# A change to a kernel

A Trainium2 kernel in raw Bass. Each change is traced through the code before it is run; then its result is given, and at the end why.

## The inputs

From the reference program:

~~~python
D_MODEL = 1024
BATCH = 1
SEQ = 256
DEPTH = 2
CTX_LEN = 256
GRID_W = 64
N_MOD = 6
CONV_DIM = 512
CONV_K = 31
MLA_HEADS = 8
Q_LORA = 384
KV_LORA = 256
QK_NOPE = 64
QK_ROPE = 32
V_HEAD = 64
QK_HEAD = QK_NOPE + QK_ROPE
AXIS_PAIRS = QK_ROPE // 4
ROPE_THETA = 10000.0
SOFTMAX_SCALE = 1.0 / math.sqrt(QK_HEAD)
Q_BLOCK = 128
GMLP_DIM = 512
GMLP_GROUPS = 8
GMLP_GROUP_DIM = GMLP_DIM // GMLP_GROUPS
CHUNK = 128
N_BRANCH = 3
COL_Q = 2 * CONV_DIM
COL_KV = COL_Q + Q_LORA
COL_KR = COL_KV + KV_LORA
COL_GM = COL_KR + QK_ROPE
COL_GATE = COL_GM + 2 * GMLP_DIM
IN_DIM = COL_GATE + N_BRANCH * D_MODEL
D_FF = 2816
N_EXPERTS = 8
TOP_K = 2
D_FF_EXPERT = 3584
MOE_BLOCK = 128
N_DENSE_LAYERS = (DEPTH + 1) // 2
N_MOE_LAYERS = DEPTH // 2
RMS_EPS = 1e-6
LN_EPS = 1e-5
kernel_name = "hybrid_conv_mla_gmlp_moe_dit"
~~~

The reference program's inputs, by name, type and shape:

~~~text
x: float32 [1, 256, 1024]
c: float32 [1, 1024]
ctx: float32 [1, 256, 1024]
c_ctx: float32 [1024]
w_mod: float32 [2, 1024, 6144]
b_mod: float32 [2, 6144]
norm_g: float32 [2, 4, 1024]
w_in: float32 [2, 1024, 5792]
b_gate: float32 [2, 3072]
conv_dw: float32 [2, 31, 512]
conv_db: float32 [2, 512]
conv_ln_g: float32 [2, 512]
conv_ln_b: float32 [2, 512]
w_conv_out: float32 [2, 512, 1024]
q_norm_g: float32 [2, 384]
w_uq: float32 [2, 384, 768]
kv_norm_g: float32 [2, 256]
w_ukv: float32 [2, 256, 1024]
w_attn_out: float32 [2, 512, 1024]
gmlp_ln_g: float32 [2, 512]
gmlp_ln_b: float32 [2, 512]
w_spatial: float32 [2, 8, 128, 128]
b_spatial: float32 [2, 8, 128]
w_gmlp_out: float32 [2, 512, 1024]
w_out: float32 [2, 1024, 1024]
ffn_w13: float32 [1, 1024, 5632]
ffn_w2: float32 [1, 2816, 1024]
router_w: float32 [1, 1024, 8]
moe_w13: float32 [1, 8, 1024, 7168]
moe_w2: float32 [1, 8, 3584, 1024]
~~~

## The kernel

This version passes the check below. Parts that the changes do not touch are left out, as marked.

~~~python
from contextlib import ExitStack
import numpy as np
import concourse.bass as bass
from concourse import mybir
F32 = mybir.dt.float32
F32R = mybir.dt.float32r
I32 = mybir.dt.int32
U32 = mybir.dt.uint32
ACT = mybir.ActivationFunctionType
ALU = mybir.AluOpType
AX = mybir.AxisListType
P = 128
D = 1024
KD = D // P
LAT = 256
TOK = 512
LAYERS = 2
# ... lines 18 to 31 left out
CH = 1024
RAW = 4
# ... lines 34 to 44 left out
NPAR = 0
# ... lines 46 to 49 left out
HN = FFE // 8
# ... lines 51 to 62 left out
EN = 12 * QUARTERS
ERAW = 6
# ... lines 65 to 81 stand in the diff
        for i in range(4):
            for s in ("cg", "ca"):
# ... lines 84 to 96 left out
        for f in range(8):
            for key, fed in [(("gate", L, f, b), [("gate", L, f, b)]) for b in range(3)] + [
# ... lines 99 to 106 stand in the diff
        if L == 0:
            k0 = 0
            for g, n in enumerate(FF_GROUPS):
                for k in range(k0, k0 + n):
# ... lines 111 to 121 stand in the diff
    return ({c: i for i, c in enumerate(chunks)}, {a: i for i, a in enumerate(accs)},
            {a: i for i, a in enumerate(parts)})
CHUNK, ACC, PART = plan()
# ... lines 125 to 131 left out
    def next(self, s, k=1):
        self.n[s] = self.n.get(s, 0) + k
        return self.n[s]
def build(nc, A, out):
    with ExitStack() as ctx:
        at = [16512]
        def place(name, shape, dt, where=None):
            size = 4 * int(np.prod(shape[1:]))
            if where is None:
                where = at[0]
                at[0] += (size + 31) // 32 * 32
            return nc.alloc_sbuf_tensor_at(name, shape, dt, offset=where)
        def sem(name):
            return ctx.enter_context(nc.semaphore(name))
        hres = place("hres", [P, KD, TOK], F32)
        par = [place(f"par{L}", [P, NPAR], F32) for L in range(LAYERS)]
# ... lines 148 to 154 stand in the diff
        rstd = place("rstd", [P, TOK], F32)
        rdiag = rstd[:, 0:2 * P].rearrange("p (t q) -> p t q", t=2)
# ... lines 157 to 161 left out
        negmax = place("negmax", [P, 2], F32)
# ... lines 163 to 170 stand in the diff
        wlo = [place(f"wlo{i}", [P, CH], F32R) for i in range(SPLIT)]
        ah = place("ah", [P, KD, TOK], F32R)
        al = place("al", [P, KD, TOK], F32R)
        u0 = at[0]
# ... lines 175 to 179 left out
        gm0 = at[0]
        gmh = place("gmh", [P, 4, TOK], F32R)
        gml = place("gml", [P, 4, TOK], F32R)
        at[0] = gm0
        cnh = place("cnh", [P, 5, TOK], F32R)
# ... lines 185 to 195 stand in the diff
        krt = place("krt", [P, 2, TOK], F32, w1 + 24576)
        kT = place("kT", [QK_HEAD, HEADS, TOK], F32, w1)
# ... lines 198 to 204 left out
        vtok = place("vtok", [P, 4, CONV], F32, w1 + 16384)
        sq4 = place("sq4", [P, 4, TOK], F32, w1 + 24576)
# ... lines 207 to 220 stand in the diff
        e_ftok = at[0]
# ... lines 222 to 243 left out
        before = [place(f"before{i}", [P, 16], F32) for i in range(2)]
        assert at[0] <= r0 + 4 * 4 * HN
        at[0] = r0
# ... lines 247 to 252 left out
        S = place("S", [P, 2, SLOTS], F32)
# ... lines 254 to 257 left out
        ids_f = place("ids_f", [P, BLOCKS], F32)
# ... lines 259 to 265 stand in the diff
        STAT, MISC = ps[2], ps[3]
        sc_bank = ps[4:6]
# ... lines 268 to 273 stand in the diff
        w_hi = sem("w_hi")
        w_lo = sem("w_lo")
        chunk_used = sem("chunk_used")
        part = sem("part")
# ... lines 278 to 284 stand in the diff
        mean_psum = sem("mean_psum")
        sumsq_psum = sem("sumsq_psum")
        ysq_used = sem("ysq_used")
        std_ready = sem("std_ready")
        rdiag_ready = sem("rdiag_ready")
        norm_t = sem("norm_t")
        x_hi = sem("x_hi")
# ... lines 292 to 342 left out
        def p_(L, name, i=0, n=1):
            c = PCOL[name] + i
            return par[L][:, c:c + n]
        def streams(n):
# ... lines 347 to 358 stand in the diff
            return (0, TOK) if t < 2 else (LAT, TOK)
# ... lines 360 to 385 stand in the diff
                        sp.dma_start(bsp[:], A["bsp"][L]).then_inc(layer_landed, 16)
            sp.wait_ge(chunk_used, total)
            sp.dma_start(iota[:], A["iota"]).then_inc(const_landed, 16)
            sp.dma_start(U[:], A["upper"]).then_inc(const_landed, 16)
            sp.dma_start(rw[:], A["rw"]).then_inc(const_landed, 16)
# ... lines 391 to 408 left out
            sp.wait_ge(e_lo, n_iter * EN + (EPRE + ERAW))
            for half in range(2):
                sp.wait_ge(fin_ready, KD // 2 * (half + 1))
# ... lines 412 to 417 stand in the diff
            def mm3(dst, wh, wl, xh, xl, first, last):
# ... lines 419 to 421 left out
            def weights(key):
                c = CHUNK[key]
                pe.wait_ge(w_lo, c + 1)
                return whi[c % SPLIT], wlo[c % SPLIT]
            def bank(key):
                a = ACC[key]
                if a >= 2:
                    pe.wait_ge(acc_free[a % 2], a // 2)
                return acc_bank[a % 2]
# ... lines 431 to 440 left out
            def stat_bank():
                if n.n.get(sumsq_psum):
                    pe.wait_ge(std_ready, n.n[sumsq_psum])
            def sum_squares(nk, src, ntok):
                stat_bank()
                for k in range(nk):
                    pe.wait_ge(sq_ready, n.next(sq_ready))
# ... lines 448 to 498 stand in the diff
                for t in ("kv1", "kr"):
# ... lines 500 to 555 left out
                def values(u):
# ... lines 557 to 562 left out
                    for i in range(nk):
                        mm = pe.matmul(o_bank[u % 2][64 * h:64 * h + 64, 0:P],
                                       V[:, lo // P + i, (2 * j + h) * VH:(2 * j + h + 1) * VH],
# ... lines 566 to 571 stand in the diff
                    if 2 <= s <= len(units) + 1:
# ... lines 573 to 584 stand in the diff
                        mm.then_inc(mean_psum, 1)
# ... lines 586 to 611 left out
                xl_seen += 8
# ... lines 613 to 634 stand in the diff
                    column_tile(("out", L, f), mh, ml, KD, nq, wait_x=xw if f == 0 else None)
                    if f == 1:
                        stat_bank()
                    if f >= 1:
                        pe.wait_ge(sq_ready, n.next(sq_ready))
                        pe.matmul(STAT[:, 0:nq], ones[:], ysq[:, (f - 1) % 2, 0:nq], start=(f == 1), stop=False,
                                  skip_group_check=True).then_inc(ysq_used, 1)
                pe.wait_ge(sq_ready, n.next(sq_ready))
# ... lines 643 to 649 stand in the diff
                    k0 = 0
# ... lines 651 to 664 stand in the diff
                                pe.wait_ge(sq_ready, n.next(sq_ready))
                                pe.matmul(STAT[:], ones[:], fh[:, (f - 1) % 2, :], start=(f == 1), stop=False,
                                          skip_group_check=True).then_inc(ysq_used, 1)
# ... lines 668 to 781 left out
        def _(act):
            n = Counts()
            hi_done = [0]
            def round_to(c_last):
                while hi_done[0] <= min(c_last, len(CHUNK) - 1):
                    c = hi_done[0]
                    act.wait_ge(raw_landed[c % RAW], 16 * (c // RAW + 1))
                    if c >= SPLIT:
                        act.wait_ge(chunk_used, c - SPLIT + 1)
                    nc.scalar.copy(whi[c % SPLIT][:], raw[c % RAW][:]).then_inc(w_hi, 1)
                    hi_done[0] += 1
            def chain(ins):
                ins.then_inc(act_chain, 1)
                act.wait_ge(act_chain, n.next(act_chain))
            def await_acc(key, chunk=None):
                round_to(CHUNK[chunk or key] + 2)
                act.wait_ge(chunk_used, CHUNK[chunk or key] + 1)
                return acc_bank[ACC[key] % 2], acc_free[ACC[key] % 2]
# ... lines 800 to 803 left out
            def root(ntok, inv_n, which):
# ... lines 805 to 812 stand in the diff
                                             bias=modT[:, s, 24 * which + k:24 * which + k + 1]).then_inc(x_hi, 1)
# ... lines 814 to 851 stand in the diff
                    act.wait_ge(free, ACC[(name, L)] // 2 + 1)
                    nc.scalar.activation(sq5[:, t, 0:ntok], c32[:, t, 0:ntok], ACT.Square).then_inc(sq_ready, 1)
# ... lines 854 to 884 left out
                for t in range(4):
                    key = ("uv", L, t)
                    b, free = await_part(key, ("uv", L)) if t < 3 else await_acc(key, ("uv", L))
# ... lines 888 to 894 stand in the diff
                            for hh_ in range(2):
                                key = ("uq", L, j, hh_)
                                b, free = (await_acc if hh_ else await_part)(key, ("uq", L, j))
# ... lines 898 to 922 left out
                    if s >= 3:
                        u = s - 3
                        j, h, t = units[u]
                        act.wait_ge(o_psum, base_u + u + 1)
                        nc.scalar.copy(oh[64 * h:64 * h + 64, j, t * P:(t + 1) * P],
                                       o_bank[u % 2][64 * h:64 * h + 64, 0:P]).then_inc(x_hi, 1)
                for i in range(4):
                    b, free = await_acc(("gv", L, i))
                    nc.scalar.activation(vT[:, i, 0:nq], b[:, 0:nq], ACT.Gelu_apprx_tanh).then_inc(free, 1)
                for i in range(4):
                    b, free = await_acc(("gu", L, i))
# ... lines 934 to 953 left out
                for i in range(4):
                    act.wait_ge(sp_done, 4 * L + i + 1)
                    nc.scalar.copy(gmh[:, i, 0:nq], uT[:, i, 0:nq]).then_inc(x_hi, 1)
                for f in range(8):
                    for b_ in range(3):
# ... lines 959 to 966 stand in the diff
                            for i in range(4):
                                act.wait_ge(norm_t, n.next(norm_t))
                                nc.scalar.activation(vT[:, i, 0:nq], cacc[:, i, 0:nq], ACT.Silu,
                                                     bias=p_(L, "conv_ln_b", i),
# ... lines 971 to 979 stand in the diff
                for f in range(8):
                    b, free = await_acc(("out", L, f))
                    nc.scalar.copy(y16[:, f, 0:nq], b[:, 0:nq]).then_inc(free, 1)
# ... lines 983 to 988 left out
                for k in range(KD):
                    act.wait_ge(res_ready, n.next(res_ready))
# ... lines 991 to 996 stand in the diff
                        for i in range(ng):
                            k = k0 + i
                            b, free = await_acc(("fa", k))
# ... lines 1000 to 1013 stand in the diff
                                    act.wait_ge(ysq_used, n.next(ysq_used))
                                nc.scalar.activation(fh[:, f % 2, :], y16[:, f, :], ACT.Square).then_inc(sq_ready, 1)
# ... lines 1016 to 1093 left out
        def _(dve):
# ... lines 1095 to 1097 left out
            def rest_to(c_last):
                while lo_done[0] <= min(c_last, len(CHUNK) - 1):
                    c = lo_done[0]
                    dve.wait_ge(w_hi, c + 1)
                    dve.tensor_tensor(wlo[c % SPLIT][:], raw[c % RAW][:], whi[c % SPLIT][:].bitcast(F32),
                                      ALU.subtract).then_inc(w_lo, 1)
                    lo_done[0] += 1
            def chain(ins):
                ins.then_inc(dve_chain, 1)
                dve.wait_ge(dve_chain, n.next(dve_chain))
            def await_acc(key, chunk=None):
                rest_to(CHUNK[chunk or key] + 2)
                dve.wait_ge(chunk_used, CHUNK[chunk or key] + 1)
                return acc_bank[ACC[key] % 2], acc_free[ACC[key] % 2]
# ... lines 1112 to 1115 left out
            def invert(ntok):
                dve.wait_ge(std_ready, n.next(std_ready))
                chain(dve.reciprocal(rstd[:, 0:ntok], std[:, 0:ntok]))
# ... lines 1119 to 1127 stand in the diff
                                                     modc[:, 2 * which, s, k:k + 1], rstd[:, lo:hi],
                                                     ALU.mult, ALU.mult).then_inc(norm_t, 1)
                    if k and dst_l is not None:
                        for i, (lo, hi, s) in enumerate(sts):
                            dve.wait_ge(x_hi, n.next(x_hi))
                            ins = dve.scalar_tensor_tensor(
                                dst_l[:, k - 1, lo:hi], t16[:, k - 1, lo:hi],
                                modT[:, s, 24 * which + k - 1:24 * which + k],
                                dst_h[:, k - 1, lo:hi].bitcast(F32), ALU.add, ALU.subtract)
                            if i == len(sts) - 1:
                                ins.then_inc(x_lo, 1)
# ... lines 1139 to 1148 left out
            def taps(count):
                for _ in range(count):
# ... lines 1151 to 1160 left out
                    if t == 0:
                        ins = dve.tensor_scalar(acc, src, w, p_(L, "conv_db", i), ALU.mult, ALU.add)
                    else:
                        dve.wait_ge(tap_done[i], (TAPS - 1) * L + t)
# ... lines 1165 to 1175 stand in the diff
                        if lo <= scale.start < hi:
                            chain(dve.scalar_tensor_tensor(modc[:, 2 * w, s, :], modT[:, s, scale], 1.0,
                                                           p_(L, "norm_g", 16 * w, 8), ALU.add, ALU.mult))
# ... lines 1179 to 1205 stand in the diff
                dve.tensor_tensor(krt[64:96, 0, 0:LAT], krt[64:96, 0, 0:LAT], krt[64:96, 1, 0:LAT],
                                  ALU.add).then_inc(free, 1)
# ... lines 1208 to 1237 left out
                for s in range(len(units) + 4):
# ... lines 1239 to 1264 left out
                    if s >= 4:
                        u = s - 4
                        j, h, t = units[u]
                        dve.wait_ge(x_hi, n.next(x_hi))
                        rows = slice(64 * h, 64 * h + 64)
                        dve.tensor_tensor(ol[rows, j, t * P:(t + 1) * P], o_bank[u % 2][rows, 0:P],
# ... lines 1271 to 1276 stand in the diff
                def centre(x):
                    chain(dve.tensor_scalar(rstd[:, 0:nq], STAT[:, 0:nq], 1.0 / CONV, None, ALU.mult))
                    for i in range(4):
                        dve.tensor_tensor(x[:, i, 0:nq], x[:, i, 0:nq], rstd[:, 0:nq], ALU.subtract).then_inc(sub_ready, 1)
# ... lines 1281 to 1314 left out
                for f in range(8):
# ... lines 1316 to 1331 left out
                    dve.tensor_tensor(m0, m0, gsig[:, 2, 0:nq], ALU.add).then_inc(norm_t, 1)
# ... lines 1333 to 1345 stand in the diff
                            k = k0 + i
                            rest_to(CHUNK[("fa", k)] + 2)
                            b, free = await_acc(("fg", k))
# ... lines 1349 to 1504 left out
def tiles(w):
    k, n = w.shape[0] // P, w.shape[1]
    w = w.reshape(k, P, n).transpose(1, 0, 2).reshape(P, k * n)
    if k * n < CH:
        w = np.concatenate([w, w[:, :CH - k * n]], axis=1)
    return w
def dense_chunk(a, key):
# ... lines 1512 to 1520 stand in the diff
        kr = w_in[L, :, COL_KR:COL_KR + 32]
        return tiles(np.concatenate([kr, kr, kr, kr[:, SWAP]], axis=1))
    if kind in ("ca", "cg", "gu", "gv"):
        c = {"ca": 0, "cg": CONV, "gu": COL_GM, "gv": COL_GM + CONV}[kind] + key[2] * P
        return tiles(w_in[L, :, c:c + P])
    if kind in ("uk", "uv"):
# ... lines 1527 to 1541 left out
    if kind in ("fa", "fg"):
# ... lines 1543 to 1550 left out
    for c, (kind, q, half, p) in enumerate(ECHUNKS):
# ... lines 1552 to 1557 left out
    row, col = (t // 64).astype(np.float32), (t % 64).astype(np.float32)
# ... lines 1559 to 1564 left out
def kernel(**inputs):
# ... lines 1566 to 1569 left out
    arrays = {
# ... lines 1571 to 1575 left out
        "ident": np.eye(P, dtype=np.float32),
# ... lines 1577 to 1583 stand in the diff
            LAYERS, 4, P, P).transpose(0, 2, 1, 3),
# ... lines 1585 to 1590 left out
    A = {k: nc.dram_tensor(f"in_{k}", v.shape, F32, kind="ExternalInput").ap() for k, v in arrays.items()}
# ... lines 1592 to 1595 left out
~~~

## The check

Each version is built for the chip and then run in the instruction-level simulator with its race detector on. The run must end, and the outputs must be finite and agree with the reference within bounds. A version can fail by a data race, a semaphore race, a deadlock, NaN or inf, wrong values, a read of memory that it has not written, or a refusal by the build. The simulator fills memory that was never written with NaN and refuses most reads of bytes that still belong to an earlier tile. The race detector takes semaphore waits and drains, with what follows from them, as order. Queue order serves between TensorE's matmuls and transposes, except in the row-tile case below; on another engine it does not order a compute instruction's write after an earlier compute instruction's read, whatever the distance. It also counts as data races, when nothing orders them, two engines on one PSUM bank and 32-partition quadrant, reads included; two matmuls from different row tiles of one tiling mode into one bank and quadrant; and two Pool instructions in which different Q7 cores both read or both write the same 16 partitions, the cores being counted from each operand's start partition. A wait on an engine's compute instruction covers its earlier compute instructions. Most reads of SBUF or PSUM bytes last written under another tensor's name are refused, padding included.

## Change 1, to the kernel above

~~~diff
--- before.py
+++ after.py
@@ -65,17 +65,15 @@
 ESPLIT = 6
 BLOCKS_MIN, BLOCKS_MAX = 4, 11
 BLOCKS = BLOCKS_MAX + 1
-MOD_FIRST = (4, 0)
+VECS = 6
+MOD_START = 2 * KD
+MOD_A = 3
+MOD_B = 8
+MODS = [(L, g, k) for L in range(LAYERS) for g in range(VECS) for k in range(KD)]
+MOD_COL = 256
 def plan():
     chunks, accs = [], []
-    between = {L: [("mod", L, n, kp) for n in range(MOD_FIRST[L], 12) for kp in range(4)] for L in range(LAYERS)}
-    def mod_between(L):
-        if between[L]:
-            chunks.append(between[L].pop(0))
     for L in range(LAYERS):
-        for n in range(MOD_FIRST[L]):
-            chunks += [("mod", L, n, kp) for kp in range(4)]
-            accs.append(("mod", L, n))
         for t in ("kv0", "kv1", "kr", "q0", "q1", "q2"):
             chunks.append((t, L))
             accs.append((t, L))
@@ -99,8 +97,6 @@
                     (("br", L, f), [("br", L, f, 0), ("br", L, f, 1)]), (("brg", L, f), [("br", L, f, 2)])]:
                 chunks.append(key)
                 accs += fed
-                if L == 0 and f:
-                    mod_between(0)
         for f in range(8):
             chunks.append(("out", L, f))
             accs.append(("out", L, f))
@@ -111,11 +107,9 @@
                     for s in ("fa", "fg"):
                         chunks.append((s, k))
                         accs.append((s, k))
-                        mod_between(1)
                 for f in range(8):
                     chunks.append(("f2", g, f))
                     accs.append(("f2", g, f))
-                    mod_between(1)
                 k0 += n
     parts = [a for a in accs if (a[0] in ("uk", "uv") and a[2] < 3) or (a[0] == "uq" and a[3] == 0)
              or (a[0] == "br" and a[3] == 0)]
@@ -148,7 +142,7 @@
         ident = place("ident", [P, P], F32)
         ones = place("ones", [P, P], F32)
         rope = place("rope", [P, LAT], F32)
-        sel2 = place("sel2", [4, 2], F32)
+        sel8 = place("sel8", [P, 8], F32)
         modT = place("modT", [P, 2, 48], F32)
         modc = place("modc", [P, 4, 2, 8], F32)
         eps = place("eps", [P, 2], F32)
@@ -163,8 +157,10 @@
         rsum = place("rsum", [P, 2], F32)
         rinv = place("rinv", [P, 2], F32)
         rowmax = place("rowmax", [P, 2], F32)
-        cs32 = place("cs32", [P, KD, 2], F32)
-        c4 = place("c4", [P, KD, 4], F32R)
+        moe_base = at[0]
+        cst = place("cst", [P, KD, 32], F32)
+        cs32 = place("cs32", [P, KD, 2], F32, at[0] + 1024)
+        modrow = [place(f"modrow{i}", [P, 256], F32) for i in range(2)]
         base = at[0]
         raw = [place(f"raw{i}", [P, CH], F32) for i in range(RAW)]
         whi = [place(f"whi{i}", [P, CH], F32R) for i in range(SPLIT)]
@@ -185,11 +181,13 @@
         cnl = place("cnl", [P, 5, TOK], F32R)
         w0 = at[0]
         t16 = place("t16", [P, KD, TOK], F32, w0)
-        modrow = [place(f"modrow{i}", [4, 512], F32, u0 + 20480 + 2048 * i) for i in range(2)]
-        modrow_g = [place(f"modrow_g{i}", [4, 512], F32, w0 + 34816 + 2048 * i) for i in range(2)]
+        mod_s = ([place(f"mod_s{i}", [P, CH], F32, u0 + 4096 * i) for i in range(13)]
+                 + [place(f"mod_s{i}", [P, CH], F32, w0 + 16384 + 4096 * (i - 13)) for i in range(13, MOD_START)])
+        mod_b = [place(f"mod_b{i}", [P, CH], F32, u0 + 20480 + 4096 * i) for i in range(MOD_B)]
         UPW = 4 * 2 * (LAT + 2 * PAD) * 4
         up = place("up", [P, 4, 2, LAT + 2 * PAD], F32, w0)
         w1 = w0 + (UPW + 31) // 32 * 32
+        mod_a = [place(f"mod_a{i}", [P, CH], F32, w) for i, w in enumerate((u0, u0 + 4096, w1 + 37888))]
         c32 = place("c32", [P, 5, TOK], F32, w1)
         sq5 = place("sq5", [P, 5, TOK], F32, w1 + 10240)
         csig = place("csig", [P, 2, TOK], F32, w1 + 20480)
@@ -207,14 +205,14 @@
         mh = place("mh", [P, KD, TOK], F32R, w0)
         ml = place("ml", [P, KD, TOK], F32R, w0 + 16384)
         gsig = place("gsig", [P, 3, TOK], F32, w1 + 32768)
-        msum = place("msum", [P, 2, TOK], F32, w1 + 38912)
+        msum = place("msum", [P, 2, TOK], F32, gm0 + 16384)
         y16 = place("y16", [P, KD, TOK], F32, u0)
         ysq = place("ysq", [P, 2, TOK], F32, u0 + 16384)
         hh = place("hh", [P, KD, TOK], F32R, w0)
         hl = place("hl", [P, KD, TOK], F32R, w0 + 16384)
         fsil = place("fsil", [P, 2, TOK], F32, w0 + 32768)
         fh = place("fh", [P, 2, TOK], F32, w0 + 36864)
-        at[0] = base
+        at[0] = moe_base
         eraw = [place(f"eraw{i}", [P, ECH], F32) for i in range(ERAW)]
         ehi = [place(f"ehi{i}", [P, ECH], F32R) for i in range(ESPLIT)]
         elo = [place(f"elo{i}", [P, ECH], F32R) for i in range(ESPLIT)]
@@ -259,7 +257,7 @@
         ids_i = place("ids_i", [P, BLOCKS], I32)
         niter_i = place("niter_i", [P, 1], I32)
         assert at[0] <= nc.sbuf_usable_end, at[0]
-        fT = place("fT", [P, KD, LAT], F32, base)
+        fT = place("fT", [P, KD, LAT], F32, moe_base)
         msq = place("msq", [P, D], F32, e_ftok)
         ps = [ctx.enter_context(nc.psum_tensor(f"bank{i}", [P, 512], F32)) for i in range(8)]
         acc_bank = ps[0:2]
@@ -268,6 +266,8 @@
         TB = ps[6]
         o_bank = (ps[7], ps[3])
         const_landed = sem("const_landed")
+        ones_landed = sem("ones_landed")
+        par_landed = sem("par_landed")
         xt_landed = sem("xt_landed")
         layer_landed = sem("layer_landed")
         raw_landed = [sem(f"raw_landed{i}") for i in range(RAW)]
@@ -278,7 +278,13 @@
         acc_free = [sem("acc_free0"), sem("acc_free1")]
         act_chain = sem("act_chain")
         dve_chain = sem("dve_chain")
+        c_landed = sem("c_landed")
         c_ready = sem("c_ready")
+        mods_landed = [sem(f"mods_landed{i}") for i in range(MOD_START)]
+        moda_landed = [sem(f"moda_landed{i}") for i in range(MOD_A)]
+        modb_landed = [sem(f"modb_landed{i}") for i in range(MOD_B)]
+        mod_used = sem("mod_used")
+        mod_taken = sem("mod_taken")
         modcol_done = sem("modcol_done")
         mod_rows = sem("mod_rows")
         sq_ready = sem("sq_ready")
@@ -347,12 +353,10 @@
             return [(0, LAT, 0)] + ([(LAT, TOK, 1)] if n == TOK else [])
         def live(L):
             return TOK if L < LAYERS - 1 else LAT
-        def row_buffer(L, g):
-            return (modrow_g if L == 0 and g >= MOD_FIRST[0] else modrow)[g % 2]
-        def rows_between():
-            rows = [(L, g) for L in range(LAYERS) for g in range(MOD_FIRST[L], 12)]
-            return {L: [(g, kp, rows.index((L, g))) for M, g in rows if M == L for kp in range(4)]
-                    for L in range(LAYERS)}
+        def mod_bank(v):
+            return (STAT if 2 <= v < VECS else sc_bank[v % 2])[:, 0:256]
+        def column_bank(v):
+            return STAT if 2 <= v < VECS else MISC
         UNITS = {L: [(j, h, t) for j in range(4) for h in range(2) for t in range(live(L) // P)]
                  for L in range(LAYERS)}
         def keys_of(t):
@@ -360,26 +364,29 @@
         def taken(eng, key):
             a = ACC[key]
             eng.wait_ge(acc_free[a % 2], a // 2 + 1)
-        n_const = 7
+        n_const = 2
         block = ctx.enter_context(nc.Block())
         @block.sync
         def _(sp):
-            sp.dma_start(cs32[:], A["cvec"]).then_inc(const_landed, 16)
-            sp.dma_start(ident[:], A["ident"]).then_inc(const_landed, 16)
-            sp.dma_start(ones[:], A["ones"]).then_inc(const_landed, 16)
-            sp.dma_start(rope[:], A["rope"]).then_inc(const_landed, 16)
-            sp.dma_start(sel2[:], A["sel2"]).then_inc(const_landed, 16)
-            for L in range(LAYERS):
-                sp.dma_start(par[L][:], A["par"][L]).then_inc(const_landed, 16)
+            sp.dma_start(cs32[:], A["cvec"]).then_inc(c_landed, 16)
+            sp.dma_start(sel8[:], A["sel8"]).then_inc(c_landed, 16)
+            sp.dma_start(hres[:], A["xT"]).then_inc(xt_landed, 16)
+            sp.dma_start(ones[:], A["ones"]).then_inc(ones_landed, 16)
+            for i in range(MOD_START):
+                sp.dma_start(mod_s[i][:], A["mod"][i]).then_inc(mods_landed[i], 16)
+                if i == KD:
+                    for L in range(LAYERS):
+                        sp.dma_start(par[L][:], A["par"][L]).then_inc(par_landed, 16)
             total = len(CHUNK)
             for c in range(total):
                 if c >= RAW:
                     sp.wait_ge(w_lo, c - RAW + 1)
                 sp.dma_start(raw[c % RAW][:], A["dense"][c]).then_inc(raw_landed[c % RAW], 16)
-                if c == RAW:
-                    sp.dma_start(hres[:], A["xT"]).then_inc(xt_landed, 16)
+                if c == RAW - 1:
+                    sp.dma_start(ident[:], A["ident"]).then_inc(const_landed, 16)
+                    sp.dma_start(rope[:], A["rope"]).then_inc(const_landed, 16)
                 for L in range(LAYERS):
-                    if c == CHUNK[("mod", L, 2, 0)]:
+                    if c == CHUNK[("q0", L)]:
                         if L:
                             sp.wait_ge(sp_done, 4 * L)
                         sp.dma_start(wsT[:], A["wsT"][L]).then_inc(layer_landed, 16)
@@ -412,6 +419,18 @@
                 ks = slice(KD // 2 * half, KD // 2 * (half + 1))
                 sp.dma_start(out[:, ks, :], hres[:, ks, 0:LAT]).then_inc(out_landed, 16)
             sp.wait_ge(out_landed, 32)
+        @block.gpsimd
+        def _(pool):
+            for i in range((VECS - 2) * KD):
+                pool.wait_ge(mod_used, MOD_START + max(i - MOD_A + 1, 0))
+                pool.dma_start(mod_a[i % MOD_A][:], A["mod"][MOD_START + i]).then_inc(moda_landed[i % MOD_A], 16)
+            pool.wait_ge(chunk_used, CHUNK[("brg", 0, 7)] + 1)
+            for i in range(VECS * KD):
+                if i == MOD_B - 1:
+                    pool.wait_ge(chunk_used, CHUNK[("out", 0, 0)] + 1)
+                if i >= MOD_B:
+                    pool.wait_ge(mod_used, VECS * KD + i - MOD_B + 1)
+                pool.dma_start(mod_b[i % MOD_B][:], A["mod"][VECS * KD + i]).then_inc(modb_landed[i % MOD_B], 16)
         @block.tensor
         def _(pe):
             n = Counts()
@@ -448,51 +467,61 @@
                     mm = pe.matmul(STAT[:, 0:ntok], ones[:], src(k), start=(k == 0), stop=(k == nk - 1))
                 mm.then_inc(sumsq_psum, 1)
                 n.next(sumsq_psum)
-            def mod_product(L, g, kp, b):
-                wh, wl = weights(("mod", L, g, kp))
-                for kk in range(2):
-                    pe.matmul(b[0:4, :], c4[:, 2 * kp + kk, :], wh[:, kk * 512:kk * 512 + 512],
-                              start=(kp + kk == 0), stop=False, skip_group_check=True)
-                    mm = pe.matmul(b[0:4, :], c4[:, 2 * kp + kk, :], wl[:, kk * 512:kk * 512 + 512],
-                                   start=False, stop=(kp == 3 and kk == 1), skip_group_check=True)
-                mm.then_inc(chunk_used, 1)
-            def turn_rows(L, g):
+            mod_next = [0]
+            def mod_chunk():
+                i = mod_next[0]
+                mod_next[0] += 1
+                v, k = i // KD, i % KD
+                if i < MOD_START:
+                    pe.wait_ge(mods_landed[i], 16)
+                    w = mod_s[i]
+                elif i < VECS * KD:
+                    pe.wait_ge(moda_landed[(i - MOD_START) % MOD_A], 16 * ((i - MOD_START) // MOD_A + 1))
+                    w = mod_a[(i - MOD_START) % MOD_A]
+                else:
+                    pe.wait_ge(modb_landed[(i - VECS * KD) % MOD_B], 16 * ((i - VECS * KD) // MOD_B + 1))
+                    w = mod_b[(i - VECS * KD) % MOD_B]
+                if k == 0 and v >= 2:
+                    pe.wait_ge(mod_rows, v if v < VECS else v - 1)
+                b = mod_bank(v)
                 for j in range(4):
-                    m = 4 * g + j
-                    mm = pe.matmul(MISC[:, 2 * m:2 * m + 2], row_buffer(L, g)[:, j * P:(j + 1) * P],
-                                   sel2[:], start=True, stop=True, skip_group_check=True)
+                    mm = pe.matmul(b[32 * j:32 * j + 32, :], cst[:, k, :], w[:, 256 * j:256 * j + 256],
+                                   start=(k == 0), stop=(k == KD - 1), skip_group_check=True)
+                mm.then_inc(mod_used, 1)
+            def turn_rows(v):
+                pe.wait_ge(mod_rows, v + 1)
+                for h in range(2):
+                    c0 = MOD_COL + 16 * (v % VECS) + 8 * h
+                    mm = pe.matmul(column_bank(v)[:, c0:c0 + 8], modrow[v % 2][:, h * P:(h + 1) * P], sel8[:],
+                                   start=True, stop=True, skip_group_check=True)
                 mm.then_inc(modcol_done, 1)
-            mod_left = rows_between()
-            def mod_between(L):
-                if not mod_left[L]:
-                    return
-                g, kp, row = mod_left[L].pop(0)
-                if kp == 0 and row >= 2:
-                    pe.wait_ge(mod_rows, row - 1)
-                mod_product(L, g, kp, sc_bank[g % 2])
-                if kp == 3 and g > MOD_FIRST[L]:
-                    pe.wait_ge(mod_rows, row)
-                    turn_rows(L, g - 1)
-            pe.wait_ge(const_landed, 16 * n_const)
-            pe.wait_ge(c_ready, 1)
+            pe.wait_ge(c_ready, 2)
             xl_seen = 0
             for L in range(LAYERS):
                 nq = live(L)
                 if L == 0:
-                    for g in range(MOD_FIRST[0] + 1):
-                        if g == 2:
+                    for v in range(2):
+                        for k in range(KD):
+                            mod_chunk()
+                        if v == 0:
+                            pe.wait_ge(ones_landed, 16)
                             sum_squares(KD, lambda k: t16[:, k, :], TOK)
-                        if g < MOD_FIRST[0]:
-                            b = bank(("mod", L, g))
-                            for kp in range(4):
-                                mod_product(L, g, kp, b)
-                        if g >= 1:
-                            taken(pe, ("mod", L, g - 1))
-                            turn_rows(L, g - 1)
+                            turn_rows(0)
+                    turn_rows(1)
                 else:
-                    pe.wait_ge(mod_rows, 24 - MOD_FIRST[0])
-                    turn_rows(L, 11)
-                    sum_squares(KD, lambda k: t16[:, k, :], TOK)
+                    for k in range(KD):
+                        mod_chunk()
+                    stat_bank()
+                    for k in range(KD):
+                        pe.wait_ge(sq_ready, n.next(sq_ready))
+                        mm = pe.matmul(STAT[:], ones[:], t16[:, k, :], start=(k == 0), stop=(k == KD - 1),
+                                       skip_group_check=True)
+                        if k == KD - 1:
+                            mm.then_inc(sumsq_psum, 1)
+                        mod_chunk()
+                    n.next(sumsq_psum)
+                    turn_rows(2 * VECS - 2)
+                    turn_rows(2 * VECS - 1)
                 xw = [xl_seen + k + 1 for k in range(KD)]
                 xl_seen += KD
                 column_tile(("kv0", L), ah, al, KD, TOK, wait_x=xw)
@@ -566,6 +595,7 @@
                                        pT[:, u % 2, i * P:(i + 1) * P], start=(i == 0), stop=(i == nk - 1))
                     mm.then_inc(o_psum, 1)
                 base_u = 0 if L == 0 else len(UNITS[0])
+                stat_bank()
                 for s in range(len(units) + 3):
                     if s < len(units):
                         scores(s)
@@ -573,12 +603,20 @@
                         turn(s - 2)
                     if s >= 3:
                         values(s - 3)
+                    if L == 0 and s >= KD and s % KD == 0:
+                        turn_rows(1 + s // KD)
+                    if L == 0 and s < (VECS - 2) * KD:
+                        mod_chunk()
+                if L == 0:
+                    pe.wait_ge(const_landed, 16 * n_const)
                 for i in range(4):
                     column_tile(("gv", L, i), ah, al, KD, nq)
                 for i in range(4):
                     column_tile(("gu", L, i), ah, al, KD, nq)
                     if i == 0:
                         stat_bank()
+                        if L == 0:
+                            pe.wait_ge(mod_taken, 2)
                         taken(pe, ("gv", L, 3))
                         for k in range(4):
                             mm = pe.matmul(STAT[:, 0:nq], ones[:], vT[:, k, 0:nq], start=(k == 0), stop=(k == 3))
@@ -613,22 +651,13 @@
                 for f in range(8):
                     for b_ in range(3):
                         column_tile(("gate", L, f, b_), ah, al, KD, nq)
-                        if L == 0 and f:
-                            mod_between(0)
                         if (f, b_) == (0, 0):
                             sum_squares(4, lambda k: sq4[:, k, 0:nq], nq)
                     if f == 0:
                         pe.wait_ge(x_lo, xl_seen)
                     column_tile(("br", L, f), uch, ucl, 4, nq, acc=("br", L, f, 0), signal=part)
                     column_tile(("br", L, f), oh, ol, 4, nq, off=512, acc=("br", L, f, 1))
-                    if L == 0 and f:
-                        mod_between(0)
                     column_tile(("brg", L, f), gmh, gml, 4, nq, acc=("br", L, f, 2))
-                    if L == 0 and f:
-                        mod_between(0)
-                if L == 0:
-                    pe.wait_ge(mod_rows, 12 - MOD_FIRST[0])
-                    turn_rows(L, 11)
                 xw = [xl_seen + k + 1 for k in range(KD)]
                 xl_seen += KD
                 for f in range(8):
@@ -643,7 +672,22 @@
                 pe.matmul(STAT[:, 0:nq], ones[:], ysq[:, 1, 0:nq], start=False, stop=True,
                           skip_group_check=True).then_inc(sumsq_psum, 1)
                 n.next(sumsq_psum)
-                sum_squares(KD, lambda k: t16[:, k, 0:nq], nq)
+                if L == 0:
+                    for k in range(KD):
+                        mod_chunk()
+                    stat_bank()
+                    for k in range(KD):
+                        pe.wait_ge(sq_ready, n.next(sq_ready))
+                        mm = pe.matmul(STAT[:], ones[:], t16[:, k, :], start=(k == 0), stop=(k == KD - 1),
+                                       skip_group_check=True)
+                        if k == KD - 1:
+                            mm.then_inc(sumsq_psum, 1)
+                        mod_chunk()
+                    n.next(sumsq_psum)
+                    turn_rows(VECS)
+                    turn_rows(VECS + 1)
+                else:
+                    sum_squares(KD, lambda k: t16[:, k, 0:nq], nq)
                 if L == 0:
                     xw = [xl_seen + k + 1 for k in range(KD)]
                     xl_seen += KD
@@ -651,14 +695,15 @@
                     for g, ng in enumerate(FF_GROUPS):
                         for k in range(k0, k0 + ng):
                             column_tile(("fa", k), ah, al, KD, TOK, wait_x=xw if k == 0 else None)
-                            mod_between(1)
                             column_tile(("fg", k), ah, al, KD, TOK)
-                            mod_between(1)
+                            if k < 2 * KD:
+                                mod_chunk()
+                            if k in (KD + 2, 2 * KD + 2):
+                                turn_rows(VECS + 1 + k // KD)
                         xw2 = [xl_seen + i + 1 for i in range(ng)]
                         xl_seen += ng
                         for f in range(8):
                             column_tile(("f2", g, f), hh, hl, ng, TOK, wait_x=xw2 if f == 0 else None)
-                            mod_between(1)
                             if g == 2 and f == 1:
                                 stat_bank()
                             if g == 2 and f >= 1:
@@ -805,8 +850,10 @@
                 act.wait_ge(sumsq_psum, n.next(sumsq_psum))
                 nc.scalar.activation(std[:, 0:ntok], STAT[:, 0:ntok], ACT.Sqrt, bias=eps[:, which:which + 1],
                                      scale=inv_n).then_inc(std_ready, 1)
-            def affine_hi(which, ntok, dst):
+            def affine_hi(which, ntok, dst, chunks_at=()):
                 for k in range(KD):
+                    if k in chunks_at:
+                        round_to(hi_done[0])
                     for lo, hi, s in streams(ntok):
                         act.wait_ge(norm_t, n.next(norm_t))
                         nc.scalar.activation(dst[:, k, lo:hi], t16[:, k, lo:hi], ACT.Identity,
@@ -814,38 +861,32 @@
             def pre_squares():
                 for k in range(KD):
                     nc.scalar.activation(t16[:, k, :], hres[:, k, :], ACT.Square).then_inc(sq_ready, 1)
-            mod_left = rows_between()
-            def mod_between(L):
-                if not mod_left[L]:
-                    return
-                g, kp, row = mod_left[L].pop(0)
-                c = CHUNK[("mod", L, g, kp)]
-                round_to(c + 2)
-                if kp == 3:
-                    act.wait_ge(chunk_used, c + 1)
-                    act.wait_ge(modcol_done, 12 * L + g - 1)
-                    nc.scalar.copy(row_buffer(L, g)[:], sc_bank[g % 2][0:4, :]).then_inc(mod_rows, 1)
-            act.wait_ge(const_landed, 16 * n_const)
-            chain(nc.scalar.activation(cs32[:], cs32[:], ACT.Silu))
-            nc.scalar.copy(c4[:, :, 0:2], cs32[:]).then_inc(x_hi, 1)
-            round_to(1)
+            def copy_rows(v):
+                act.wait_ge(mod_used, KD * (v + 1))
+                if v >= 2:
+                    act.wait_ge(modcol_done, v - 1)
+                nc.scalar.copy(modrow[v % 2][:], mod_bank(v)).then_inc(mod_rows, 1)
+            act.wait_ge(c_landed, 32)
+            act.wait_ge(c_ready, 1)
+            nc.scalar.activation(cst[:, :, 0:2], cs32[:], ACT.Silu).then_inc(c_ready, 1)
             for L in range(LAYERS):
                 nq = live(L)
-                for g in range(MOD_FIRST[L]):
-                    if g == 2:
-                        act.wait_ge(xt_landed, 16)
-                        pre_squares()
-                    for kp in range(4):
-                        round_to(CHUNK[("mod", L, g, kp)] + 2)
-                    b, free = await_acc(("mod", L, g), ("mod", L, g, 3))
-                    if g >= 2:
-                        act.wait_ge(modcol_done, g - 1)
-                    nc.scalar.copy(modrow[g % 2][:], b[0:4, :]).then_inc(free, 1)
-                if L:
+                if L == 0:
+                    act.wait_ge(xt_landed, 16)
+                    pre_squares()
+                    copy_rows(0)
+                    root(TOK, 1.0 / D, 0)
+                    copy_rows(1)
+                    act.wait_ge(par_landed, 32)
+                    round_to(0)
+                    affine_hi(0, TOK, ah, (3, 6))
+                else:
                     act.wait_ge(res_ready, n.next(res_ready, KD))
                     pre_squares()
-                root(TOK, 1.0 / D, 0)
-                affine_hi(0, TOK, ah)
+                    root(TOK, 1.0 / D, 0)
+                    copy_rows(2 * VECS - 2)
+                    copy_rows(2 * VECS - 1)
+                    affine_hi(0, TOK, ah)
                 def low_rank(t, name, ntok):
                     b, free = await_acc((name, L))
                     nc.scalar.copy(c32[:, t, 0:ntok], b[:, 0:ntok]).then_inc(free, 1)
@@ -888,7 +929,11 @@
                     nc.scalar.copy(V[:, t, :], b[:]).then_inc(free, 1)
                 units = UNITS[L]
                 base_u = 0 if L == 0 else len(UNITS[0])
+                if L == 0:
+                    act.wait_ge(const_landed, 16 * n_const)
                 for s in range(len(units) + 3):
+                    if L == 0 and s >= KD and s % KD == 0:
+                        copy_rows(1 + s // KD)
                     if s < len(units):
                         j, h, t = units[s]
                         if (h, t) == (0, 0):
@@ -959,8 +1004,6 @@
                         b, free = await_acc(("gate", L, f, b_))
                         nc.scalar.activation(gsig[:, b_, 0:nq], b[:, 0:nq], ACT.Sigmoid,
                                              bias=p_(L, "b_gate", 8 * b_ + f)).then_inc(free, 1)
-                        if L == 0 and f:
-                            mod_between(0)
                         if (f, b_) == (0, 0):
                             root(nq, 1.0 / CONV, 1)
                         if (f, b_) == (0, 1):
@@ -971,9 +1014,6 @@
                                                      scale=p_(L, "conv_ln_g", i)).then_inc(vt_ready, 1)
                                 act.wait_ge(vt_ready, 8 * L + 4 + i + 1)
                                 nc.scalar.copy(uch[:, i, 0:nq], vT[:, i, 0:nq]).then_inc(x_hi, 1)
-                    if L == 0 and f:
-                        mod_between(0)
-                        mod_between(0)
                     round_to(CHUNK[("brg", L, f)] + 2)
                     act.wait_ge(norm_t, n.next(norm_t))
                     nc.scalar.copy(mh[:, f, 0:nq], msum[:, f % 2, 0:nq]).then_inc(x_hi, 1)
@@ -991,6 +1031,8 @@
                     nc.scalar.activation(t16[:, k, 0:nq], hres[:, k, 0:nq], ACT.Square).then_inc(sq_ready, 1)
                 root(nq, 1.0 / D, 0)
                 if L == 0:
+                    copy_rows(VECS)
+                    copy_rows(VECS + 1)
                     affine_hi(1, TOK, ah)
                     k0 = 0
                     for g, ng in enumerate(FF_GROUPS):
@@ -1000,14 +1042,13 @@
                             if k >= 2:
                                 taken(act, ("fg", k - 2))
                             nc.scalar.activation(fsil[:, k % 2, :], b[:], ACT.Silu).then_inc(free, 1)
-                            mod_between(1)
                             round_to(CHUNK[("fg", k)] + 2)
                             taken(act, ("fg", k))
                             nc.scalar.copy(hh[:, i, :], fh[:, k % 2, :]).then_inc(x_hi, 1)
-                            mod_between(1)
+                            if k in (KD, 2 * KD):
+                                copy_rows(VECS + 1 + k // KD)
                         for f in range(8):
                             b, free = await_acc(("f2", g, f))
-                            mod_between(1)
                             if g == 2:
                                 act.wait_ge(free, ACC[("f2", g, f)] // 2 + 1)
                                 if f >= 2:
@@ -1119,9 +1160,11 @@
             def lo_of(dst, x, hi_part):
                 dve.wait_ge(x_hi, n.next(x_hi))
                 dve.tensor_tensor(dst, x, hi_part.bitcast(F32), ALU.subtract).then_inc(x_lo, 1)
-            def modulated(which, ntok, dst_h, dst_l):
+            def modulated(which, ntok, dst_h, dst_l, chunks_at=()):
                 sts = streams(ntok)
                 for k in range(KD + 1):
+                    if k in chunks_at:
+                        rest_to(lo_done[0])
                     if k < KD:
                         for lo, hi, s in sts:
                             dve.scalar_tensor_tensor(t16[:, k, lo:hi], hres[:, k, lo:hi],
@@ -1165,11 +1208,13 @@
                         ins = dve.scalar_tensor_tensor(acc, src, w, acc, ALU.mult, ALU.add)
                     ins.then_inc(tap_done[i] if t < TAPS - 1 else conv_sum, 1)
             def modulation(L, lo, hi):
-                dve.wait_ge(modcol_done, 12 * L + hi // 4)
-                cols = MISC[:, 0:96].rearrange("p (m s) -> p s m", s=2)
+                dve.wait_ge(modcol_done, VECS * L + hi // 8)
+                cols = column_bank(VECS * L + lo // 8)[:, MOD_COL:MOD_COL + 96].rearrange("p (m s) -> p s m", s=2)
                 for s in range(2):
-                    chain(dve.tensor_tensor(modT[:, s, lo:hi], cols[:, s, lo:hi], p_(L, "b_mod", lo, hi - lo),
-                                            ALU.add))
+                    ins = dve.tensor_tensor(modT[:, s, lo:hi], cols[:, s, lo:hi], p_(L, "b_mod", lo, hi - lo),
+                                            ALU.add)
+                ins.then_inc(mod_taken, 1)
+                dve.wait_ge(mod_taken, n.next(mod_taken))
                 for s in range(2):
                     for w in range(2):
                         scale, gate = slice(24 * w + 8, 24 * w + 16), slice(24 * w + 16, 24 * w + 24)
@@ -1179,27 +1224,26 @@
                         if lo <= gate.start < hi:
                             chain(dve.tensor_tensor(modc[:, 2 * w + 1, s, :], modT[:, s, gate],
                                                     p_(L, "norm_g", 16 * w + 8, 8), ALU.mult))
-            dve.wait_ge(const_landed, 16 * n_const)
             chain(dve.memset(eps[:, 0:1], RMS_EPS))
             chain(dve.memset(eps[:, 1:2], LN_EPS))
-            dve.wait_ge(x_hi, n.next(x_hi))
-            dve.tensor_tensor(c4[:, :, 2:4], cs32[:], c4[:, :, 0:2].bitcast(F32), ALU.subtract).then_inc(c_ready, 1)
-            rest_to(1)
+            dve.memset(cst[:], 0.0).then_inc(c_ready, 1)
             for L in range(LAYERS):
                 nq = live(L)
-                for g in range(MOD_FIRST[L]):
-                    for kp in range(4):
-                        rest_to(CHUNK[("mod", L, g, kp)] + 2)
-                modulation(L, 0, 16 if L == 0 else 48)
                 invert(TOK)
                 if L == 0:
+                    dve.wait_ge(par_landed, 32)
+                    modulation(0, 0, 16)
                     dve.wait_ge(xt_landed, 16)
-                modulated(0, TOK, ah, al)
+                modulated(0, TOK, ah, al, (2, 5, 8) if L == 0 else ())
+                if L:
+                    modulation(1, 16, 48)
                 chain(dve.memset(up[:, :, :, 0:PAD], 0.0))
                 chain(dve.memset(up[:, :, :, PAD + LAT:], 0.0))
                 for t in ("kv0", "kv1"):
                     rest_to(CHUNK[(t, L)] + 2)
                 b, free = await_acc(("kr", L))
+                if L == 0:
+                    dve.wait_ge(const_landed, 16 * n_const)
                 dve.wait_ge(sig_ready, n.next(sig_ready))
                 chain(dve.tensor_tensor(krt[64:96, 1, 0:LAT], b[96:128, 0:LAT], rope[96:128, :], ALU.mult))
                 chain(dve.tensor_tensor(krt[64:96, 0, 0:LAT], b[64:96, 0:LAT], rope[64:96, :], ALU.mult))
@@ -1271,6 +1315,8 @@
                                           oh[rows, j, t * P:(t + 1) * P].bitcast(F32),
                                           ALU.subtract).then_inc(o_ready, 1)
                     taps(TAPS_UNIT[L])
+                if L == 0:
+                    modulation(0, 16, 48)
                 for i in range(4):
                     rest_to(CHUNK[("gv", L, i)] + 2)
                     taps(TAPS_GV)
@@ -1333,13 +1379,12 @@
                     lo_of(ml[:, f, 0:nq], m0, mh[:, f, 0:nq])
                 for f in range(8):
                     rest_to(CHUNK[("out", L, f)] + 2)
-                    if L == 0 and f == 0:
-                        modulation(L, 16, 48)
                 invert(nq)
                 residual(0, nq, y16)
                 invert(nq)
                 if L == 0:
                     modulated(1, TOK, ah, al)
+                    modulation(1, 0, 16)
                     k0 = 0
                     for g, ng in enumerate(FF_GROUPS):
                         for i in range(ng):
@@ -1512,9 +1557,6 @@
     kind, L = key[0], key[1]
     w_in = a["w_in"]
     col = {"kv0": COL_KV, "kv1": COL_KV + P, "q0": COL_Q, "q1": COL_Q + P, "q2": COL_Q + 2 * P}
-    if kind == "mod":
-        _, _, g, kp = key
-        return tiles(a["w_mod"][L, kp * 256:(kp + 1) * 256, g * 512:(g + 1) * 512])
     if kind in col:
         return tiles(w_in[L, :, col[kind]:col[kind] + P])
     if kind == "kr":
@@ -1577,7 +1619,8 @@
         "ones": np.ones((P, P), np.float32),
         "upper": np.triu(np.ones((P, P), np.float32), 1),
         "iota": np.tile(np.arange(SLOTS, dtype=np.float32), (P, 1)),
-        "sel2": np.tile(np.eye(2, dtype=np.float32), (2, 1)),
+        "sel8": np.stack([np.arange(P) == 32 * (i // 2) + i % 2 for i in range(8)], axis=1).astype(np.float32),
+        "mod": a["w_mod"].reshape(LAYERS, KD, P, VECS, 2, 4, P).transpose(0, 3, 1, 2, 5, 4, 6).reshape(-1, P, CH),
         "rope": rotations(),
         "wsT": a["w_spatial"].transpose(0, 3, 1, 2),
         "bsp": np.repeat(a["b_spatial"].reshape(LAYERS, 4, 2, 1, P), 64, axis=3).reshape(
~~~

### Trace

1. The hunks, in order.
- Plan: `MOD_FIRST` and the ("mod", ...) chunks and accs go. `MOD_START`=16, `MOD_A`=3, `MOD_B`=8 and `MOD_COL`=256 come in.
- Places: sel2 becomes sel8. `cst`, `modrow` [P,256] x2 and `moe_base` appear, and `cs32` moves to `at[0] + 1024`. mod_s, mod_b and mod_a overlay working buffers. msum moves to gm0+16384. The expert area and fT start at moe_base.
- Semaphores: ones_landed, par_landed, c_landed, mods/moda/modb_landed, mod_used, mod_taken.
- Banks: `mod_bank` gives STAT for v=2..5, otherwise sc_bank. `column_bank` gives STAT or MISC from column 256.
- SP: new load order, n_const=2. A gpsimd stream feeds mod_a and mod_b.
- PE: mod_chunk (four 32-column tiles) and turn_rows at the start, in attention, after "out", in the FFN (mod_chunk at k<16) and at L1 start.
- ACT: copy_rows. DVE: memset of cst, modulation in four calls. Host: "sel8" and "mod".

2. Is the host layout right? `reshape(LAYERS, KD, P, VECS, 2, 4, P)` names L,k,p,v,h,j,q, and the transpose gives L,v,k,p,j,h,q. Chunk 8v+k of a layer therefore has columns 256j+128h+q. Output rows 32j and 32j+1 hold the two streams. sel8 column i picks row 32*(i//2)+i%2, so turn_rows writes column 256+16v+8h+2j+s. Modulation reads 256+2m+s with m=8v+4h+j, which agrees.

3. Do unwritten rows reach the transpose? DVE memsets all of cst, ACT waits `c_ready, 1` and writes `cst[:, :, 0:2]`, and PE waits `c_ready, 2`. All 32 stationary columns are finite, so all 128 rows of modrow are written and zero outside the picked rows. The same c_ready covers the eps memsets for ACT's root.

4. cs32 lies inside modrow[1]. Could copy_rows(1) overwrite it before the Silu has read it, both being on ACT? copy_rows(1) waits mod_used 16, PE's matmuls wait c_ready 2, and that increment belongs to the Silu. Ordered.

5. Are four column tiles in one bank legal? The outputs start at 0, 32, 64 and 96, each M=32 with K=128. The Trainium skill's TensorE page allows those column tiles, and its PSUM page lets different column tiles share a bank; only row tiles may not. The zero region is bank x written quadrant, so each `start=(k == 0)` clears only its own quadrant.

6. L0 start by hand. PE runs chunks 0..7, waits ones_landed, and sum_squares takes ACT's eight squares. turn_rows(0) waits mod_rows 1, which copy_rows(0) gives at mod_used 8. Chunks 8..15 follow, and turn_rows(1) waits mod_rows 2, given after root. No cycle. DVE waits modcol_done 2, then reads MISC.
`round_to` inside affine_hi takes chunks 1 and 2 at k=3 and 6. Would chunk 2 wait on chunk_used? Only if SPLIT<3, and await_acc's existing CHUNK+2 lookahead suggests SPLIT>=3. DVE at k=2,5,8 needs w_hi 1,2,3. ACT gives the second after norm_t for k<=2 and the third after k<=5, both already issued by DVE.

7. Attention in L0: 32 units, s=0..34. PE's mod_chunk at s=0 is i=16, v=2, needing mod_rows 2. At s=8 turn_rows(2) waits mod_rows 3 and precedes chunk 24 (v=3, k=0), so its start=True does not break an open group in STAT. At s=32 turn_rows(5) closes the run.
ACT at s=8 wants mod_used 24, issued at PE s=7. ACT step 7 has already waited for values(4), also PE step 7, and the chunk after it needs only its DMA. At s=32 copy_rows(5) wants mod_used 48 and modcol_done 4, which turn_rows(3) supplied.
The added `stat_bank()` frees STAT from the earlier root.

8. Is STAT handed on safely? Modulation(0,16,48) waits modcol_done 6, reads STAT on DVE and makes mod_taken 2. PE waits `mod_taken, 2` before the mean matmuls. ACT's last STAT read precedes mod_rows 6, which PE waited on. No two engines meet there.

9. Weight slots on Pool. For mod_a, i=0,1,2 wait mod_used 16 and i=3 waits 17, when chunk 16 has left slot 0. Slots u0 and u0+4096 replace mod_s[0] and [1], already consumed. The third is w1+37888..41984; gsig's last 1024 bytes lie in it but are written in the gate phase. Other tenants of that range and of u0 stand in lines left out, so those are not settled line by line.
For mod_b, 20480+8*4096=53248 and 13*4096=53248 reach the same point. With cnh and cnl taking 20480 from gm0, the layout fits w0=u0+53248 if four 8192-byte buffers precede gm0. mod_b[0..6] wait for `CHUNK[("brg", 0, 7)]`, the last reader of gmh and gml. mod_b[7] falls on msum: its wait is out(0,0), which waited for all eight x_lo of ml, hence for DVE's and ACT's msum reads. From i=8 the wait is 49, chunk 48 consumed.

10. Second set. After "out" PE does v=6, then v=7 between the square sums; mod_rows 5 and 6 exist. FFN k=0..15 gives v=8,9. ACT copies 8 at k=8 (mod_used 72) and 9 at k=16 (80). PE turns them at k=10 and 18, both below 22. L1 does v=10 and 11, needing mod_rows 9 and 10. The total is 16+32+16+16+16=96.
modrow reuse waits modcol_done v-1 every time. MISC is ps[3], also o_bank[1]: between L0 attention and L1 attention only turn_rows is printed writing it. Turning 8 at k=10 against DVE's modulation(1,0,16): PE has by then waited for acc_free from fg tiles that DVE takes later in its order, and a wait covers earlier DVE instructions.

11. Does modulation(1,0,16) destroy live L0 values? It writes modT 0..15 and modc 0. L0's later users read modT 24..31 and modc 1 to 3. modulation(1,16,48) runs after modulated(0) of L1, whose x_hi waits order the previous readers.

12. Removed counts: the x_hi increment for c4 goes with DVE's `n.next(x_hi)`, and acc indices are recomputed by plan(). const_landed 32 means ident and rope; later increments follow chunk_used total, so they cannot meet that wait. DVE waits before rope, ACT before attention. PE waits after attention, and an earlier ident read by PE would stand in unseen lines.

13. Space: cst 1024 and modrow 2048 replace about 192 bytes. The dense top falls from w1+43008 to w1+41984, a net rise near 1.9 KiB; the total cannot be formed from the printed lines. The expert area starts at moe_base, so its end does not grow. Its first loads follow `chunk_used, total`, after cst and modrow are dead; its exact overlaps with y16 and t16 are unseen.

14. Weighing: no printed chain fails. The riskiest new access is mod_b[7] over msum, closed by `pool.wait_ge(chunk_used, CHUNK[("out", 0, 0)] + 1)`. Next is STAT shared by products, columns and statistics, closed by `pe.wait_ge(mod_taken, 2)`. What remains is unseen layout around u0, w1+37888 and the expert area. The forecast is a pass.

Verdict before the run: it passes the check (chance of passing: 79 in 100).

### Result

The version passed the check.

## Why change 1 passed

A near version failed with a data race:

~~~text
RaceCondition: Single-core race (core 0)
READ(eps_58) without proper synchronization with prior op WRITE(eps_58) which is DVE instruction #2, but this READ is only synchronized with DVE instructions through #1.
Prior Instruction I-11987 : DVE Memset out=[dt.float32@eps_58_set:[[2, 128], [1, 1]]] mode=Const constant=897988541  update:S[dve_chain]++1
Current Instruction I-9492 : ACT Activation wait:S[sumsq_psum]>=1 out=[dt.float32@std_60_set:[[512, 128], [1, 512]]] in=[dt.float32@bank2_set:[[512, 128], [1, 512]], dt.float32@eps_58_set:[[2, 128], [1, 1]], 0.0009765625, 0] func=ActivationFunctionType.Sqrt  update:S[std_ready]++1
~~~

From that version to this one (the hunks that bear on the fault; 12 others are left out):

~~~diff
--- before.py
+++ after.py
@@ -1218,7 +1225,7 @@
                             chain(dve.tensor_tensor(modc[:, 2 * w + 1, s, :], modT[:, s, gate],
                                                     p_(L, "norm_g", 16 * w + 8, 8), ALU.mult))
-            dve.memset(cst[:], 0.0).then_inc(c_ready, 1)
             chain(dve.memset(eps[:, 0:1], RMS_EPS))
             chain(dve.memset(eps[:, 1:2], LN_EPS))
+            dve.memset(cst[:], 0.0).then_inc(c_ready, 1)
             for L in range(LAYERS):
                 nq = live(L)
~~~

The easiest place to break was the start of the DVE stream. The old const and `c4` handshakes are gone, and `root` on ACT reads `eps` with no wait on `dve_chain`. Its order comes only from `c_ready`: ACT waits `c_ready, 1`, PE waits `c_ready, 2`, and PE's `sumsq_psum` leads to the Sqrt.

The page of checks says that a wait on an engine's compute instruction covers its earlier compute instructions. Here `dve.memset(cst[:], 0.0).then_inc(c_ready, 1)` stands after both chained memsets of `eps`, so `c_ready` covers them.

The near version issued the `cst` memset first. It was then DVE instruction #1, and the `eps[:, 0:1]` memset became #2. The message says exactly this: I-11987 writes `eps_58` as #2, and I-9492, the Sqrt waiting `sumsq_psum` >= 1, is synchronised only through #1. The constant 897988541 is the bit pattern of 1e-6, `RMS_EPS`. `chain` makes only DVE wait on itself.

In the kernel before the change, the `c4` subtraction carried `c_ready` after both memsets, which protected the same read.

On a chip. No chip run of this version is shown, and a pass in the simulator leaves that open.

The trace in hindsight. The forecast was right. Step 3 decided it with "The same c_ready covers the eps memsets for ACT's root", which is the very edge the near version lacked, though step 14 did not rank it as the riskiest access. Step 13 is false in "a net rise near 1.9 KiB": 1024 + 2048 - 192 - 1024 is 1856 bytes, about 1.8 KiB. Steps 9 and 13 rested on left-out lines for the layout near `u0`, `w1 + 37888` and the expert overlaps, step 9 also on a guess of four 8192-byte buffers, and step 12 on unseen `ident` reads. The pass settles those doubts for the simulator only.

To carry over. When a start-up handshake is replaced, list every constant the same engine writes there and check that the remaining signal is attached to a compute instruction issued after all of them, since, of that engine's compute instructions, a wait covers only that one and earlier ones.
